# Early prefetch and split of the first two latent-projection weight tiles during the context down-projection, and a reordering of the final down-weight loads

A Trainium2 kernel in raw Bass, reviewed for correctness before it was run.

## The reference

~~~python
import math
import jax, jax.numpy as jnp
from jax import lax
import numpy as np
D_MODEL = 1024
BATCH = 1
SEQ = 1024
DEPTH = 2
GRID_W = 64
CTX_LEN = 256
N_MIXERS = 2
N_HYENA = (DEPTH + 1) // 2
N_MLA = DEPTH // 2
ALPHA = (2.0 * DEPTH) ** 0.25
BETA = (8.0 * DEPTH) ** -0.25
LN_EPS = 1e-6
RMS_EPS = 1e-6
HY_ORDER = 2
HY_EMB = 33
HY_FILT_W = 64
HY_TARGET = 1e-2
HY_FAST = 0.3
HY_SLOW = 1.5
MLA_HEADS = 8
Q_LORA = 384
KV_LORA = 256
QK_NOPE = 128
QK_ROPE = 64
V_DIM = 128
ROPE_BASE = 10000.0
ATTN_SCALE = (QK_NOPE + QK_ROPE) ** -0.5
Q_BLOCK = 128
D_FF = -(-8 * D_MODEL // (3 * 256)) * 256
kernel_name = "hybrid_hyena_mla_dit_block"
def layer_norm(x, g, b):
    xf = x.astype(jnp.float32)
    mu = xf.mean(-1, keepdims=True)
    var = jnp.square(xf - mu).mean(-1, keepdims=True)
    return ((xf - mu) * lax.rsqrt(var + LN_EPS) * g + b).astype(x.dtype)
def rms_norm(x, g):
    xf = x.astype(jnp.float32)
    return (xf * lax.rsqrt(jnp.square(xf).mean(-1, keepdims=True) + RMS_EPS) * g).astype(x.dtype)
def ada(cond, w_mod, b_mod):
    m = jax.nn.silu(cond) @ w_mod + b_mod
    return jnp.split(m[..., None, :], 6, axis=-1)
def swiglu(h, wg, wu, wd):
    return (jax.nn.silu(h @ wg) * (h @ wu)) @ wd
def short_conv(u, w, b):
    L = u.shape[1]
    up = jnp.pad(u, ((0, 0), (1, 1), (0, 0)))
    return up[:, :L] * w[0] + up[:, 1:L + 1] * w[1] + up[:, 2:] * w[2] + b
def hyena_filters(L, fw1, fb1, fw2, fb2, fw3, freq):
    t = jnp.linspace(0.0, 1.0, L, dtype=jnp.float32)[:, None]
    bands = (HY_EMB - 1) // 2
    w = 2.0 * math.pi * jnp.arange(L, dtype=jnp.float32)[:, None] / L
    f = jnp.linspace(1e-4, bands - 1, bands, dtype=jnp.float32)[None, :]
    feats = jnp.concatenate([t, jnp.cos(f * w), -jnp.sin(f * w)], axis=-1)
    hdn = jnp.sin(freq[0] * (feats @ fw1 + fb1))
    hdn = jnp.sin(freq[1] * (hdn @ fw2 + fb2))
    h = (hdn @ fw3).reshape(L, HY_ORDER, 2, D_MODEL)
    deltas = jnp.linspace(math.log(HY_TARGET) / HY_SLOW, math.log(HY_TARGET) / HY_FAST,
                          D_MODEL, dtype=jnp.float32)
    decay = jnp.exp(-t * jnp.abs(deltas))
    return h * decay[:, None, None, :]
def bidir_long_conv(z, h_fwd, h_bwd, bias):
    L = z.shape[1]
    k = jnp.concatenate([h_fwd, jnp.zeros_like(h_fwd[:1]), h_bwd[1:][::-1]], axis=0)
    kf = jnp.fft.rfft(k.astype(jnp.float32), n=2 * L, axis=0)
    zf = jnp.fft.rfft(z.astype(jnp.float32), n=2 * L, axis=1)
    y = jnp.fft.irfft(zf * kf, n=2 * L, axis=1)[:, :L]
    return (y + z.astype(jnp.float32) * bias).astype(z.dtype)
def hyena_mixer(h, w_in, b_in, conv_w, conv_b, fw1, fb1, fw2, fb2, fw3, freq, fbias, w_out, b_out):
    L = h.shape[1]
    u = short_conv(h @ w_in + b_in, conv_w, conv_b)
    x1, x2, v = jnp.split(u, 3, axis=-1)
    filt = hyena_filters(L, fw1, fb1, fw2, fb2, fw3, freq)
    z = v
    for n, gate in enumerate((x1, x2)):
        z = gate * bidir_long_conv(z, filt[:, n, 0], filt[:, n, 1], fbias[n])
    return z @ w_out + b_out
def axial_rope_tables(rows):
    row = jnp.repeat(jnp.arange(rows), GRID_W).astype(jnp.float32)
    col = jnp.tile(jnp.arange(GRID_W), rows).astype(jnp.float32)
    n = QK_ROPE // 4
    inv = ROPE_BASE ** (-jnp.arange(n, dtype=jnp.float32) / n)
    ang = jnp.concatenate([row[:, None] * inv, col[:, None] * inv], axis=-1)
    return jnp.cos(ang), jnp.sin(ang)
def apply_rope(x, cos, sin):
    x1, x2 = jnp.split(x, 2, axis=-1)
    return jnp.concatenate([x1 * cos - x2 * sin, x1 * sin + x2 * cos], axis=-1)
def mla_queries(h, wdq, gq, wuq, rope):
    B, L, _ = h.shape
    q = (rms_norm(h @ wdq, gq) @ wuq).reshape(B, L, MLA_HEADS, QK_NOPE + QK_ROPE)
    q_nope, q_rope = q[..., :QK_NOPE], q[..., QK_NOPE:]
    if rope is not None:
        cos, sin = rope
        q_rope = apply_rope(q_rope, cos[:, None, :], sin[:, None, :])
    return q_nope, q_rope
def mla_keys_values(h, wdkv, gkv, wkr, wuk, wuv, rope):
    B, L, _ = h.shape
    ckv = rms_norm(h @ wdkv, gkv)
    k_nope = (ckv @ wuk).reshape(B, L, MLA_HEADS, QK_NOPE)
    v = (ckv @ wuv).reshape(B, L, MLA_HEADS, V_DIM)
    k_rope = h @ wkr
    if rope is not None:
        cos, sin = rope
        k_rope = apply_rope(k_rope, cos, sin)
    return k_nope, k_rope, v
def attend(qn, qr, kn, kr, v):
    s = jnp.einsum('bqhd,bkhd->bhqk', qn, kn) + jnp.einsum('bqhr,bkr->bhqk', qr, kr)
    p = jax.nn.softmax(s.astype(jnp.float32) * ATTN_SCALE, axis=-1).astype(v.dtype)
    return jnp.einsum('bhqk,bkhd->bqhd', p, v)
def attend_blocks(qn, qr, kn, kr, v):
    B, L, H, _ = qn.shape
    nb = L // Q_BLOCK
    qn_b = jnp.moveaxis(qn.reshape(B, nb, Q_BLOCK, H, QK_NOPE), 1, 0)
    qr_b = jnp.moveaxis(qr.reshape(B, nb, Q_BLOCK, H, QK_ROPE), 1, 0)
    out = lax.map(lambda a: attend(a[0], a[1], kn, kr, v), (qn_b, qr_b))
    return jnp.moveaxis(out, 0, 1).reshape(B, L, H * V_DIM)
def setup_inputs(seed: int = 0) -> dict:
    key = jax.random.key(seed)
    ks = iter(jax.random.split(key, 48))
    def nrm(shape, std):
        return std * jax.random.normal(next(ks), shape, jnp.float32)
    D = D_MODEL
    H = MLA_HEADS
    return {
        "x": nrm((BATCH, SEQ, D), 1.0),
        "c": nrm((BATCH, D), 1.0),
        "ctx": nrm((BATCH, CTX_LEN, D), 1.0),
        "c_ctx": nrm((D,), 1.0),
        "mod_w": nrm((DEPTH, D, 6 * D), 0.5 * D ** -0.5),
        "mod_b": nrm((DEPTH, 6 * D), 0.02),
        "ln_g": 1.0 + nrm((DEPTH, 2, D), 0.02),
        "ln_b": nrm((DEPTH, 2, D), 0.02),
        "hy_w_in": nrm((N_HYENA, D, 3 * D), D ** -0.5),
        "hy_b_in": nrm((N_HYENA, 3 * D), 0.02),
        "hy_conv_w": nrm((N_HYENA, 3, 3 * D), 3 ** -0.5),
        "hy_conv_b": nrm((N_HYENA, 3 * D), 0.02),
        "hy_fw1": nrm((N_HYENA, HY_EMB, HY_FILT_W), HY_EMB ** -0.5),
        "hy_fb1": nrm((N_HYENA, HY_FILT_W), 0.02),
        "hy_fw2": nrm((N_HYENA, HY_FILT_W, HY_FILT_W), HY_FILT_W ** -0.5),
        "hy_fb2": nrm((N_HYENA, HY_FILT_W), 0.02),
        "hy_fw3": nrm((N_HYENA, HY_FILT_W, HY_ORDER * 2 * D), 0.02 * HY_FILT_W ** -0.5),
        "hy_freq": 1.0 + nrm((N_HYENA, 2, HY_FILT_W), 0.02),
        "hy_fbias": nrm((N_HYENA, HY_ORDER, D), 0.5),
        "hy_w_out": nrm((N_HYENA, D, D), BETA * D ** -0.5),
        "hy_b_out": nrm((N_HYENA, D), 0.02),
        "mla_wdq": nrm((N_MLA, D, Q_LORA), D ** -0.5),
        "mla_gq": 1.0 + nrm((N_MLA, Q_LORA), 0.02),
        "mla_wuq": nrm((N_MLA, Q_LORA, H * (QK_NOPE + QK_ROPE)), Q_LORA ** -0.5),
        "mla_wdkv": nrm((N_MLA, D, KV_LORA), D ** -0.5),
        "mla_gkv": 1.0 + nrm((N_MLA, KV_LORA), 0.02),
        "mla_wkr": nrm((N_MLA, D, QK_ROPE), D ** -0.5),
        "mla_wuk": nrm((N_MLA, KV_LORA, H * QK_NOPE), KV_LORA ** -0.5),
        "mla_wuv": nrm((N_MLA, KV_LORA, H * V_DIM), KV_LORA ** -0.5),
        "mla_wo": nrm((N_MLA, H * V_DIM, D), BETA * (H * V_DIM) ** -0.5),
        "ffn_wg": nrm((DEPTH, D, D_FF), D ** -0.5),
        "ffn_wu": nrm((DEPTH, D, D_FF), D ** -0.5),
        "ffn_wd": nrm((DEPTH, D_FF, D), BETA * D_FF ** -0.5),
    }
def reference(x, c, ctx, c_ctx, mod_w, mod_b, ln_g, ln_b,
              hy_w_in, hy_b_in, hy_conv_w, hy_conv_b, hy_fw1, hy_fb1, hy_fw2, hy_fb2,
              hy_fw3, hy_freq, hy_fbias, hy_w_out, hy_b_out,
              mla_wdq, mla_gq, mla_wuq, mla_wdkv, mla_gkv, mla_wkr, mla_wuk, mla_wuv, mla_wo,
              ffn_wg, ffn_wu, ffn_wd):
    B, L, _ = x.shape
    rows = L // GRID_W
    rope = axial_rope_tables(rows)
    xs, cs = x, ctx
    for i in range(DEPTH):
        last = i == DEPTH - 1
        j = i // N_MIXERS
        use_hyena = i % N_MIXERS == 0
        ctx_needed = (not last) or (not use_hyena)
        sh1, sc1, g1, sh2, sc2, g2 = ada(c, mod_w[i], mod_b[i])
        hx = xs * (1.0 + sc1) + sh1
        if ctx_needed:
            csh1, csc1, cg1, csh2, csc2, cg2 = ada(c_ctx, mod_w[i], mod_b[i])
            hc = cs * (1.0 + csc1) + csh1
        if use_hyena:
            hp = (hy_w_in[j], hy_b_in[j], hy_conv_w[j], hy_conv_b[j], hy_fw1[j], hy_fb1[j],
                  hy_fw2[j], hy_fb2[j], hy_fw3[j], hy_freq[j], hy_fbias[j], hy_w_out[j], hy_b_out[j])
            yx = hyena_mixer(hx, *hp)
            yc = None if last else hyena_mixer(hc, *hp)
        else:
            kvp = (mla_wdkv[j], mla_gkv[j], mla_wkr[j], mla_wuk[j], mla_wuv[j])
            qp = (mla_wdq[j], mla_gq[j], mla_wuq[j])
            kc_n, kc_r, vc = mla_keys_values(hc, *kvp, None)
            kx_n, kx_r, vx = mla_keys_values(hx, *kvp, rope)
            qx_n, qx_r = mla_queries(hx, *qp, rope)
            k_n = jnp.concatenate([kc_n, kx_n], axis=1)
            k_r = jnp.concatenate([kc_r, kx_r], axis=1)
            v_all = jnp.concatenate([vc, vx], axis=1)
            yx = attend_blocks(qx_n, qx_r, k_n, k_r, v_all) @ mla_wo[j]
            yc = None
            if not last:
                qc_n, qc_r = mla_queries(hc, *qp, None)
                yc = attend(qc_n, qc_r, kc_n, kc_r, vc).reshape(B, cs.shape[1], MLA_HEADS * V_DIM) @ mla_wo[j]
        xs = layer_norm(ALPHA * xs + g1 * yx, ln_g[i, 0], ln_b[i, 0])
        xs = layer_norm(ALPHA * xs + g2 * swiglu(xs * (1.0 + sc2) + sh2, ffn_wg[i], ffn_wu[i], ffn_wd[i]),
                        ln_g[i, 1], ln_b[i, 1])
        if not last:
            cs = layer_norm(ALPHA * cs + cg1 * yc, ln_g[i, 0], ln_b[i, 0])
            cs = layer_norm(ALPHA * cs + cg2 * swiglu(cs * (1.0 + csc2) + csh2, ffn_wg[i], ffn_wu[i], ffn_wd[i]),
                            ln_g[i, 1], ln_b[i, 1])
    return xs
_drawn_inputs = setup_inputs
def setup_inputs(seed=0):
    import zlib
    import numpy as np
    out = dict(_drawn_inputs(seed))
    spreads = {}
    factors = {'ctx': 8.0,
     'c_ctx': 8.0,
     'mod_b': 6.181,
     'hy_b_in': 8.0,
     'hy_conv_b': 8.0,
     'hy_fw1': 2.973,
     'hy_fb1': 8.0,
     'hy_fb2': 8.0,
     'hy_fw3': 3.112,
     'hy_freq': 8.0,
     'hy_b_out': 8.0,
     'mla_wdq': 7.459,
     'mla_gq': 8.0,
     'mla_wuq': 7.406,
     'mla_gkv': 8.0,
     'mla_wkr': 8.0,
     'mla_wuk': 8.0}
    for name, (base, spread) in spreads.items():
        noise = np.random.default_rng([zlib.crc32(name.encode()), seed]).standard_normal(out[name].shape)
        drawn = base * np.exp(spread * noise) if base else spread * noise
        out[name] = __import__('jax').numpy.asarray(drawn.astype(out[name].dtype))
    for name, factor in factors.items():
        out[name] = (out[name] * factor).astype(out[name].dtype)
    return out
~~~

## The kernel before

This version passed the check below.

Parts that the change does not touch are left out, as marked.

~~~python
from contextlib import ExitStack
import math
import numpy as np
import concourse.bass as bass
from concourse import mybir
F32 = mybir.dt.float32
F32R = mybir.dt.float32r
ACT = mybir.ActivationFunctionType
ALU = mybir.AluOpType
AX_X = mybir.AxisListType.X
P = 128
D = 1024
KD = D // P
L_X = 1024
L_C = 256
T_ALL = L_X + L_C
CHUNKS = {T_ALL: [(0, 512, 0), (512, 512, 0), (1024, 256, 1)], L_X: [(0, 512, 0), (512, 512, 0)]}
D_FF = 2816
NF = D_FF // P
ALPHA = 4.0 ** 0.25
EPS = 1e-6
EMB = 33
FILT = 64
CW = 256
NCH = D // CW
HEADS = 8
NOPE, ROPE, VD = 128, 64, 128
QL, KVL = 384, 256
SCALE = (NOPE + ROPE) ** -0.5
NKT = T_ALL // P
MAGIC = 12582912.0
TURN_MAX = 0.4999999
VEC = {}
# ... lines 34 to 38 left out
NVEC = _at
# ... lines 40 to 43 left out
def dft_constants(L):
    N = 2 * L
    NB = N // P
    S = 64 // NB
# ... lines 48 to 111 left out
def filter_constants(L):
    N = 2 * L
    NB = N // P
# ... lines 115 to 129 left out
def constants():
# ... lines 131 to 136 left out
    col = np.tile(np.arange(64), rows).astype(np.float32)
# ... lines 138 to 165 left out
def build(nc, a, out):
    NBX, NBC = 2 * L_X // P, 2 * L_C // P
    NPOS = P * (NBX + NBC)
    NFC = NPOS // 512
    NBS = (NBX, NBC)
    NIT = NCH + 1
    STEPS = [("K", 0, q) for q in range(4)] + [("Z", 0, 0), ("S", 0, 0)]
# ... lines 173 to 181 left out
    u_dram = nc.dram_tensor("u_scratch", (3 * KD, P, T_ALL), F32, kind="Internal").ap()
    r_dram = nc.dram_tensor("residual_scratch", (P, KD, T_ALL), F32, kind="Internal").ap()
    z_dram = nc.dram_tensor("z_scratch", (KD, P, L_X), F32, kind="Internal").ap()
    t_dram = nc.dram_tensor("hidden_scratch", (7, NF // 2, P, 512), F32, kind="Internal").ap()
    g_dram = nc.dram_tensor("context_hidden_scratch", (NF // 2, P, 512), F32, kind="Internal").ap()
    ctx = ExitStack()
    with ctx:
        def sem(name):
            return ctx.enter_context(nc.semaphore(name))
        def sb(stack, name, shape, dt=F32):
            return stack.enter_context(nc.sbuf_tensor(name, shape, dt))
# ... lines 193 to 246 left out
        NP = NF // 2
        w0 = place("mod_w0", 12, [P, KD, 18 * P])
        gsp = [place(f"gsp{i}", 4 * i, [P, 2, 512], F32R) for i in range(3)]
        R = place("R", 92, [P, KD, T_ALL])
        BLOCK_AT = (12, 28, 44, 60, 76, 132, 148)
        HB = [place(f"HB{i}", k, [P, 2, 4, 512], F32R) for i, k in enumerate(BLOCK_AT)]
        HR = [place(f"HR{i}", k + 8, [P, 4, 512]) for i, k in enumerate(BLOCK_AT)]
# ... lines 254 to 257 left out
        sum_a = place("sum_a", 196, [P, T_ALL])
        rstd, rstd_x1 = place("rstd", 201, [P, 512]), place("rstd_x1", 60, [P, 512])
        gc = [R[:, 4 + i, 512:L_X] for i in range(2)]
        sq_x0, sq_cx, sq_x1 = place("sq_x0", 12, [P, KD, 512]), place("sq_cx", 0, [P, KD, 256]), place("sq_x1", 132, [P, KD, 512])
        rst = place("rst", 76, [P, KD, 512])
        G11, G22, G21, G12 = (R[:, 2 * i:2 * i + 2, L_X:T_ALL] for i in range(4))
        gt = [R[:, j, 512:L_X] for j in range(4)]
        traw = place("traw", 12, [P, 4, 512])
        wdh = [place(f"wdh{i}", 20 + 4 * i, [P, 2, 512], F32R) for i in range(3)]
        tsp = [place(f"tsp{i}", 32 + 4 * i, [P, 2, 512], F32R) for i in range(3)]
        wd = [place(f"wd{i}", k, [P, NP, 512]) for i, k in enumerate((44, 164, 66, 132))]
        sum_b = place("sum_b", 186, [P, T_ALL])
        sq_d = [place("sq_d0", 44, [P, KD, 512]), place("sq_d1", 168, [P, KD, 512])]
        cwr = [place(f"cwr{i}", k, [P, D]) for i, k in enumerate((191, 195, 132, 136, 164))]
        cwh = [place(f"cwh{i}", k, [P, 2, D], F32R) for i, k in enumerate((0, 140, 148))]
        gcr = [place(f"gcr{i}", k, [P, 512]) for i, k in enumerate((199, 184, 160))]
        gcs = [place(f"gcs{i}", k, [P, 2, 512], F32R) for i, k in enumerate((8, 156))]
        HsM = place("HsM", 12, [P, KD, 2, T_ALL], F32R)
        HsMr = place("HsMr", 12, [P, KD, 2, T_ALL])
        sq_m = place("sq_m", 132, [P, KD, 256])
        krt, cq, ckv = place("krt", 164, [P, T_ALL]), place("cq", 169, [P, 3, L_X]), place("ckv", 191, [P, 2, T_ALL])
        dup, identm = place("dup", 181, [P, P]), place("identm", 181.5, [P, P])
        cs = place("cs", 186, [P, T_ALL])
        MIX_CHUNK = ((12, 28, 512), (60, 44, 512), (76, 84, 256))
        mix_hi = [place(f"mix_hi{c}", hi, [P, KD, n], F32R) for c, (hi, lo, n) in enumerate(MIX_CHUNK)]
        mix_lo = [place(f"mix_lo{c}", lo, [P, KD, n], F32R) for c, (hi, lo, n) in enumerate(MIX_CHUNK)]
        mix_raw = [place(f"mix_raw{c}", lo, [P, KD, n]) for c, (hi, lo, n) in enumerate(MIX_CHUNK)]
        mring_w = [place(f"mix_w_raw{i}", 2 * i, [P, 4, P]) for i in range(6)]
        keep_hi = [place(f"keep_hi{m}", 132 + 8 * m, [P, KD, P], F32R) for m in range(KD)]
        keep_lo = [place(f"keep_lo{m}", 136 + 8 * m, [P, KD, P], F32R) for m in range(KD)]
        with ExitStack() as s:
# ... lines 289 to 321 left out
        ps = ctx.enter_context(nc.psum_tensor("ps", [P, 8, 512], F32))
        def col(name, i=0):
            return vecs[:, VEC[name] + i:VEC[name] + i + 1]
        def cols(name, i, n):
            return vecs[:, VEC[name] + i:VEC[name] + i + n]
        def mod(layer, which, k, c):
# ... lines 328 to 340 left out
        class Stream:
            raw = [sem(f"ring_w{i}_loaded") for i in range(2)]
            hi, lo = sem("ring_w_high"), sem("ring_w_split")
            def __init__(self, name, base, loads):
                self.t0, self.base, self.loads = 0, base, loads
                self.full = sem(f"{name}_chunk_done")
# ... lines 347 to 362 left out
        class Wino:
# ... lines 364 to 371 left out
            csilu, chid, cstored = sem("context_silu_ready"), sem("context_hidden_ready"), sem("context_hidden_stored")
            def __init__(self, l, weights, blocks, loads, norm_x0, norm_x1):
                self.l, self.n0, self.n1 = l, norm_x0, norm_x1
                self.order = ((7,) if l == 0 else ()) + (0, 1, 2, 3, 4, 5, 6)
# ... lines 376 to 400 left out
        DOWN_SUM_AT = {"S1": 12, "S2": 14, "S4": 19, "S3": 30}
        DOWN_SUMS = sorted(((w, kt) for w in DOWN_SUM_AT for kt in range(NP)),
                           key=lambda x: (DOWN_SUM_AT[x[0]] + x[1], ("S1", "S2", "S4", "S3").index(x[0])))
        W_IN, W_OUT, W_LAT = 24, KD, 15
        CTX_W = 2 * (W_IN + W_OUT) + (16 + 7) * NP
# ... lines 406 to 408 left out
        NAT, CROSS = (0, 1, 2, 3), (0, 2, 1, 3)
# ... lines 410 to 418 left out
        GC_LOADS = [len(range(i, NP, 3)) for i in range(3)]
# ... lines 420 to 423 left out
        GC_AT = [RAW0[0][i] + 16 * (NP + (2, 0, 1)[i]) for i in range(3)]
        CW_AT = (48, 48, 48, 32, 16)
# ... lines 426 to 430 left out
        WR_AT = (0,) * 4 + (24 * (NCH + 4),) * 2
        s_yhi, s_ylo = sem("mixer_output_high"), sem("mixer_output_split")
        O_AT = 3 * KD
        s_rsp = sem("residual_spilled")
        s_rld = [sem(f"residual_half{i}_reloaded") for i in range(2)]
        SPILLED = (80, 160)
# ... lines 437 to 475 left out
        s_m0 = sem("row_max_raw")
        def wtile(w, m):
            return w[bass.ds(m, 1)].rearrange("o p k n -> (o p) k n")
        def loops(eng, n, body):
# ... lines 480 to 495 left out
        def split_hi(act, sm, t, h, C, first):
            act.wait_ge(sm.raw[h], (t + (sm.t0 + 1)) * 16)
            if not first:
                act.wait_ge(sm.full, (t * 2 + (h - 1)) * C)
            act.activation(whi[h][:], wraw[h][:], ACT.Copy).then_inc(sm.hi, 1)
        def split_lo(dve, sm, t, h):
            dve.wait_ge(sm.hi, t * 2 + (2 * sm.t0 + h + 1))
            dve.tensor_tensor(wlo[h][:], wraw[h][:], whi[h][:].bitcast(F32), ALU.subtract).then_inc(sm.lo, 1)
        def stream_act_begin(act, sm):
            for h in range(2):
# ... lines 506 to 509 left out
        def stream_act(act, sm, tiles, T, evac, unroll=False):
            C = len(CHUNKS[T])
# ... lines 512 to 529 left out
        def run(eng, n, body, unroll):
# ... lines 531 to 533 left out
            else:
                loops3(eng, n, body)
        def mm3(pe, o, wh, wl, xh, xl, start, stop, onto=False):
            pe.matmul(o, wh, xh, start=start, stop=False, skip_group_check=onto)
            pe.matmul(o, wh, xl, start=False, stop=False, skip_group_check=onto)
            return pe.matmul(o, wl, xh, start=False, stop=stop, skip_group_check=onto)
        def stream_pe(pe, sm, tiles, X, T, before=None, per_k=None):
            C = len(CHUNKS[T])
            def body(i, first):
                for j in range(2):
                    for h in range(2):
                        pe.wait_ge(sm.lo, i * 4 + (2 * sm.t0 + 2 * j + h + 1))
                        for c, (t0, n, _) in enumerate(CHUNKS[T]):
                            if first and j == 0 and h == 0 and before:
# ... lines 548 to 559 left out
        def tile_done(sm, i, j, c, C):
            return (i * 4 + (2 * j + 1)) * C + (c + 1)
        def tile_load(sp, sm, t, src):
            for h in range(2):
                if t:
                    sp.wait_ge(sm.lo, sm.base + 2 * t + h - 1)
                sp.dma_start(wraw[h][:], src[:, 4 * h:4 * h + 4, :]).then_inc(sm.raw[h], 16)
        def tile_high(act, sm, t):
            for h in range(2):
                act.wait_ge(sm.raw[h], 16 * (sm.loads + t + 1))
                if t:
                    act.wait_ge(sm.full, 2 * t + h - 1)
                act.activation(whi[h][:], wraw[h][:], ACT.Copy).then_inc(sm.hi, 1)
        def tile_low(dve, sm, t, h):
            dve.wait_ge(sm.hi, sm.base + 2 * t + h + 1)
            dve.tensor_tensor(wlo[h][:], wraw[h][:], whi[h][:].bitcast(F32), ALU.subtract).then_inc(sm.lo, 1)
        def tile_pe(pe, sm, t, n, x, ready):
            for h in range(2):
                pe.wait_ge(sm.lo, sm.base + 2 * t + h + 1)
                if t >= 2 and h == 0:
                    pe.wait_ge(sm.free[t % 2], t // 2)
                for k in range(4 * h, 4 * h + 4):
                    ready(k)
                    hi, lo = x(k)
                    mm = mm3(pe, bank(t % 2, n), whi[h][:, k % 4, :], wlo[h][:, k % 4, :], hi, lo, k == 0, k == KD - 1)
                mm.then_inc(sm.full, 1)
        def mean(pe, L, S, b):
            pe.wait_ge(s_sum, L.sums)
            pe.matmul(bank(b, L.n_), ones[:], S[:, L.cols], start=True, stop=True).then_inc(L.mu, 1)
        def var(pe, L, sq, b):
            for h in range(4):
                pe.wait_ge(L.sq, 4 * L.ci + h + 1)
                for k in range(2):
                    mm = pe.matmul(bank(b, L.n_), ones[:], sq[:, 2 * h + k, :], start=(h == 0 and k == 0), stop=(h == 3 and k == 1))
                mm.then_inc(L.var, 1)
        def centre(dve, L, b):
            dve.wait_ge(L.mu, L.ci + 1)
            for h in L.order:
                r = R[:, 2 * h:2 * h + 2, L.cols]
                mu = bank(b, L.n_).unsqueeze(1).to_broadcast([P, 2, L.n_])
                dve.tensor_tensor(r, r, mu, ALU.subtract).then_inc(L.d, 1)
        def squares(act, L, sq):
            for i, h in enumerate(L.order):
                act.wait_ge(L.d, 4 * L.ci + i + 1)
                act.activation(sq[:, 2 * i:2 * i + 2, :], R[:, 2 * h:2 * h + 2, L.cols], ACT.Square).then_inc(L.sq, 1)
        def deviation(act, L, b):
            act.wait_ge(L.var, 4 * L.ci + 4)
            if L.ci:
                act.wait_ge(L.n, 4 * L.ci)
            act.activation(L.rstd[:, 0:L.n_], bank(b, L.n_), ACT.Sqrt, bias=eps_t[:]).then_inc(L.std, 1)
        def inverse(dve, L):
            dve.wait_ge(L.std, L.ci + 1)
            dve.reciprocal(L.rstd[:, 0:L.n_], L.rstd[:, 0:L.n_]).then_inc(L.rs, 1)
        def normed(dve, L):
            dve.wait_ge(L.rs, L.ci + 1)
            dve.wait_ge(L.sq, 4 * L.ci + 4)
            for h in L.order:
                r = R[:, 2 * h:2 * h + 2, L.cols]
                dve.tensor_tensor(r, r, L.rstd[:, 0:L.n_].unsqueeze(1).to_broadcast([P, 2, L.n_]), ALU.mult).then_inc(L.n, 1)
        def modulated(act, L, k, dst):
            act.wait_ge(L.n, L.normed_at(k // 2))
# ... lines 621 to 626 left out
        def first_half_act(act, L, ks):
            for k in ks:
                act.wait_ge(L.r, L.RES + k + 1)
                modulated(act, L, k, R[:, k, 0:512])
                act.wait_ge(L.ht, L.HT + k + 1)
                act.activation(HB[k // 4][:, 0, k % 4, :], R[:, k, 0:512], ACT.Copy).then_inc(L.hi, 1)
        def first_half_residual(dve, L, ks):
            for k in ks:
# ... lines 635 to 642 left out
        def context_act(act, L, ks):
            for k in ks:
                modulated(act, L, k, hcr[:, k, :])
                act.wait_ge(L.ht, L.HT + k + 1)
                act.activation(hc[:, 0, k, :], hcr[:, k, :], ACT.Copy).then_inc(L.hi, 1)
                residual(act, L, k, R[:, k, L.cols])
        def context_dve(dve, L, ks):
# ... lines 650 to 652 left out
        SECOND_KS = (0, 4, 1, 5, 2, 6, 3, 7)
# ... lines 654 to 659 left out
        def token_sums(dve, w):
            dve.wait_ge(s_rsp, 128 if w.l else 48)
            for j in range(4):
# ... lines 663 to 665 left out
                dve.wait_ge(w.n1.ht, w.n1.HT + 2 * j + 2)
                dve.wait_ge(w.hs, base + 1)
                dve.tensor_tensor(HR[2][:, j, :], HR[6][:, j, :], HR[4][:, j, :], ALU.subtract).then_inc(w.hs, 1)
                dve.wait_ge(w.hs, base + 2)
                dve.tensor_tensor(HR[5][:, j, :], R[:, 4 + j, 0:512], HR[2][:, j, :], ALU.subtract).then_inc(w.hs, 1)
                if j >= 2:
# ... lines 672 to 676 left out
        def block_high(act, w, i, j):
            act.wait_ge(w.hs, w.HS + {2: 3 * j + 2, 3: 12 + j + 1, 4: 12, 5: 12, 6: 16}[i])
            act.activation(HB[i][:, 0, j, :], HR[i][:, j, :], ACT.Copy).then_inc(w.xhi, 1)
        def block_low(dve, w, i, j):
            dve.wait_ge(w.xhi, w.block_at(i, j))
# ... lines 682 to 697 left out
        MIX = (p_out, p_wo)
        MIX_FIRST = ((3, 0, 1, 2, 4, 5, 6, 7), (3, 4, 5, 0, 1, 2, 6, 7))
        MIX_LAST = (6, 7, 4, 5, 3, 0, 1, 2)
# ... lines 701 to 710 left out
        def mix_load(sp, l, t):
            for h in range(2):
                j = 2 * t + h
                if j >= 6:
                    sp.wait_ge(MIX[l].lo, MIX[l].base + j - 5)
                sp.dma_start(mring_w[mix_slot(j)][:], wtile(a["w_out" if l == 0 else "w_o"], MIX_FIRST[l][t])[:, 4 * h:4 * h + 4, :]
                             ).then_inc(s_wr[mix_slot(j)], 16)
        def mix_high(act, l, t):
            m = MIX_FIRST[l][t]
            for h in range(2):
                j = 2 * t + h
                act.wait_ge(s_wr[mix_slot(j)], mix_loaded(l, j))
                act.activation(keep_hi[m][:, 4 * h:4 * h + 4, :], mring_w[mix_slot(j)][:], ACT.Copy).then_inc(MIX[l].hi, 1)
        def mix_low(dve, l, t):
            m = MIX_FIRST[l][t]
            for h in range(2):
                j = 2 * t + h
                dve.wait_ge(MIX[l].hi, MIX[l].base + j + 1)
                dve.tensor_tensor(keep_lo[m][:, 4 * h:4 * h + 4, :], mring_w[mix_slot(j)][:],
                                  keep_hi[m][:, 4 * h:4 * h + 4, :].bitcast(F32), ALU.subtract).then_inc(MIX[l].lo, 1)
        def mix_x_at(l, c, k):
            return l * 3 * KD + {0: 0, 2: KD, 1: (2 - l) * KD}[c] + k + 1
        def mix_x_raw(l, c, k):
            return oT[:, c, k, :] if l else mix_raw[c][:, k, :]
        def mix_x_high(act, l, c, ks):
            for k in ks:
                act.activation(mix_hi[c][:, k, :], mix_x_raw(l, c, k), ACT.Copy).then_inc(s_yhi, 1)
        def mix_x_low(dve, l, c, ks):
            for k in ks:
# ... lines 740 to 742 left out
        def mix_bank(t, n):
            return bank(2 + t % 2, n)
        def mix_pe(pe, l, t, middle=lambda: None):
            sm = MIX[l]
            c, m = mix_at(l, t)
            n = CHUNKS[T_ALL][c][1]
            for h in range(2):
                if t < KD:
                    pe.wait_ge(sm.lo, sm.base + 2 * t + h + 1)
                if t >= 2 and h == 0:
                    pe.wait_ge(sm.free[t % 2], t // 2)
# ... lines 754 to 862 left out
        W_SLOT = {7: 2, 0: 0, 1: 1, 2: 0, 3: 0, 4: 2, 5: 3, 6: 1}
        W_FREED = {0: 3, 2: 4, 3: 5, 1: 6}
        BANK_OF = (0, 1, 0, 2, 0, 2, 0)
        BEGINS = (True, True, False, True, False, False, False)
        def half(ap):
            return ap.rearrange("p (a b) -> p a b", a=2)
        def gu_load(sp, w, n, s_):
            for q in range(2):
                if n:
                    sp.wait_ge(w.lo, w.W + w.unit(n - 1, W_FREED[s_], q) + 1)
                sp.dma_start(graw[:, q, s_, :], a["w_gu"][w.l, n, q, s_]).then_inc(w.raw[q][s_], 16)
        def gu_sync(sp, w):
            def store(n, what, src, i):
                sp.wait_ge(w.hid, w.hid_at(n, what))
                sp.dma_start(half(t_dram[i, n]), src).then_inc(w.stored, 16)
            for n in range(NP):
                more = n + 1 < NP
                if more:
                    gu_load(sp, w, n + 1, 0)
                else:
                    sp.wait_ge(w.stored, w.ST + 16 * 3 * n)
                store(n, "11", G11, 0)
                if more:
                    gu_load(sp, w, n + 1, 2)
                    gu_load(sp, w, n + 1, 3)
                else:
                    down_first(sp, w)
                store(n, "22", G22, 6)
                if more:
                    gu_load(sp, w, n + 1, 1)
                else:
                    down_second(sp, w)
                store(n, "21", G21, 1)
                if not more:
                    down_third(sp, w)
                if w.l == 0:
                    sp.wait_ge(w.chid, n + 1)
                    sp.dma_start(g_dram[n], gc[n % 2]).then_inc(w.cstored, 16)
                if not more:
                    for v in range(4, 7):
                        hidden_load(sp, w, v)
                for j, (what, i) in enumerate((("T1", 4), ("T2", 2), ("T3", 3), ("T4", 5))):
                    sp.wait_ge(w.hid, w.hid_at(n, what))
                    sp.dma_start(t_dram[i, n], gt[j]).then_inc(w.tstored, 16)
        def gu_split_hi(act, w, U):
            n, i, q = w.at(U)
            if i in (0, 1, 5, 7):
                act.wait_ge(w.raw[q][W_SLOT[i]], w.RAW[q][W_SLOT[i]] + 16 * (n + 1))
            else:
                act.wait_ge(w.wsum, w.wsum_at(n, q, {2: "S2", 3: "S3", 4: "S1", 6: "S4"}[i]))
            if U >= 3:
                act.wait_ge(w.done, w.DONE + U - 2)
            elif U == 0:
                act.wait_ge(w.lo, w.W)
            act.activation(gsp[U % 3][:, 0, :], graw[:, q, W_SLOT[i], :], ACT.Copy).then_inc(w.hi, 1)
        def gu_sums(dve, w, n, q, first):
            g = [graw[:, q, s_, :] for s_ in range(4)]
            if first:
                for s_ in (2, 3):
                    dve.wait_ge(w.raw[q][s_], w.RAW[q][s_] + 16 * (n + 1))
                dve.tensor_tensor(g[2], g[2], g[3], ALU.add).then_inc(w.wsum, 1)
                dve.wait_ge(w.wsum, w.wsum_at(n, q, "S1"))
# ... lines 925 to 928 left out
        def gu_split_lo(dve, w, U):
# ... lines 930 to 935 left out
            dve.tensor_tensor(gsp[U % 3][:, 1, :], graw[:, q, W_SLOT[i], :], gsp[U % 3][:, 0, :].bitcast(F32), ALU.subtract
                              ).then_inc(w.lo, 1)
        def gu_bank(i, q):
            return bank(3 * q + BANK_OF[i])
        def context_bank(i, q):
            return ps[:, 6 + q, (0 if i < 2 else 256):(256 if i < 2 else 512)]
        def gu_pe(pe, w):
            Lc, L1 = norms[0, 2], w.n1
            for U in range(w.units):
                n, i, q = w.at(U)
                pe.wait_ge(w.lo, w.W + U + 1)
                if n and i == 0 and q == 0:
                    pe.wait_ge(w.silu, w.SILU + 4 * n)
# ... lines 949 to 986 left out
        def gu_act(act, w):
# ... lines 988 to 991 left out
            for U in range(w.units):
                n, i, q = w.at(U)
                if i == 0 or i == 3:
# ... lines 995 to 998 left out
                    act.wait_ge(w.done, w.DONE + U + 1)
                    act.activation(kept[:, q, 0, :], gu_bank(i, q), ACT.Copy).then_inc(w.kept, 1)
                elif i == 2:
                    if q == 1:
# ... lines 1003 to 1006 left out
                    act.wait_ge(w.done, w.DONE + U + 1)
                    act.activation(kept[:, q, 1, :], gu_bank(i, q), ACT.Copy).then_inc(w.kept, 1)
                elif q == 1 and i in (4, 5):
                    act.wait_ge(w.blk, w.blk_at(n, i, 0))
# ... lines 1011 to 1101 left out
        D_HALF = ((0, 0), (0, 0), (1, 0), (1, 1), (1, 1), (1, 0), (0, 1))
        D_FINAL = (1, 4, 5, 6)
# ... lines 1104 to 1137 left out
        def down_high(act, w, v):
# ... lines 1139 to 1155 left out
            act.wait_ge(w.raw[1][v % 4], w.RAW[1][v % 4] + 16 * (NP + v // 4 + 1))
            act.activation(tsp[v % 3][:, 0, :], traw[:, v % 4, :], ACT.Copy).then_inc(w.xhi, 1)
        def down_split(dve, w, v):
            i, kt = v // NP, v % NP
            for what, k in DOWN_SUMS:
                if DOWN_SUM_AT[what] + k == v:
                    g = [wd[s_][:, k, :] for s_ in range(4)]
                    if what == "S1":
                        dve.wait_ge(w.raw[0][3], w.RAW[0][3] + 16 * (NP + 2))
                        dve.tensor_tensor(g[2], g[2], g[3], ALU.add).then_inc(w.wsum, 1)
                    elif what == "S2":
# ... lines 1167 to 1174 left out
            dve.tensor_tensor(wdh[v % 3][:, 1, :], wd[W_SLOT[i]][:, kt, :], wdh[v % 3][:, 0, :].bitcast(F32), ALU.subtract
                              ).then_inc(w.lo, 1)
            dve.wait_ge(w.xhi, w.X + 20 + v + 1)
            dve.tensor_tensor(tsp[v % 3][:, 1, :], traw[:, v % 4, :], tsp[v % 3][:, 0, :].bitcast(F32), ALU.subtract
# ... lines 1179 to 1190 left out
        def down_dve(dve, w, count):
# ... lines 1192 to 1194 left out
            L = norms[2 * w.l + 1, 0]
# ... lines 1196 to 1208 left out
        def down_pe(pe, w):
            L = norms[2 * w.l + 1, 0]
            for v in range(7 * NP):
                i, kt = v // NP, v % NP
                pe.wait_ge(w.lo, w.W + w.units + v + 1)
                pe.wait_ge(w.xlo, w.X + 20 + v + 1)
                for mp in range(4):
# ... lines 1216 to 1235 left out
        def cd_weight_load(sp, w, s):
            if s >= 5:
                sp.wait_ge(w.lo, CTX_W + s - 4)
            sp.dma_start(cwr[s % 5][:], a["w_dc"][cd_f(s)]).then_inc(s_x[s % 5], 16)
        def cd_hidden_load(sp, w, n):
            if n >= 3:
                sp.wait_ge(w.xlo, w.X + 20 + 7 * NP + n - 2)
            sp.dma_start(gcr[n % 3][:], g_dram[n]).then_inc(w.raw[0][n % 3], 16)
        def context_down_sync(sp, w):
            sp.wait_ge(w.cstored, 16 * NP)
            cd_weight_load(sp, w, 0)
            cd_hidden_load(sp, w, 0)
            cd_weight_load(sp, w, 1)
            sp.wait_ge(w.lo, CTX_W)
            sp.wait_ge(w.xlo, w.X + 20 + 7 * NP)
            sp.wait_ge(w.full, w.FULL + 28)
# ... lines 1252 to 1256 left out
        def cd_high(act, w, s):
# ... lines 1258 to 1261 left out
            if s >= 3:
                act.wait_ge(s_cd, s - 2)
            act.activation(cwh[s % 3][:, 0, :], cwr[s % 5][:], ACT.Copy).then_inc(w.hi, 1)
            if s % 2 == 0:
                act.wait_ge(w.raw[0][n % 3], GC_AT[n % 3] + 16 * (n // 3 + 1))
                if n >= 2:
                    act.wait_ge(s_cd, 2 * n - 2)
                act.activation(gcs[n % 2][:, 0, :], gcr[n % 3][:], ACT.Copy).then_inc(w.xhi, 1)
        def cd_low(dve, w, s):
            n = s // 2
            dve.wait_ge(w.hi, CTX_W + s + 1)
            dve.tensor_tensor(cwh[s % 3][:, 1, :], cwr[s % 5][:], cwh[s % 3][:, 0, :].bitcast(F32), ALU.subtract).then_inc(w.lo, 1)
            if s % 2 == 0:
                dve.wait_ge(w.xhi, w.X + 20 + 7 * NP + n + 1)
# ... lines 1276 to 1278 left out
        def context_down_pe(pe, w):
            L = norms[1, 1]
            pe.wait_ge(L.std, 4)
            for s in range(NF):
                n = s // 2
                pe.wait_ge(w.lo, CTX_W + s + 1)
                pe.wait_ge(w.xlo, w.X + 20 + 7 * NP + n + 1)
                o = slice(256 * (s % 2), 256 * (s % 2) + 256)
                for m in range(KD):
# ... lines 1288 to 1290 left out
                    if s == NF - 1:
                        mm.then_inc(s_cdone, 1)
                if s < NF - 1:
                    mm.then_inc(s_cd, 1)
                if s == 2:
                    mean(pe, L, sum_b, 0)
                if s == 8:
                    var(pe, L, sq_d[1], 1)
        def norm_high(act, L, ks):
            for k in ks:
                modulated(act, L, k, HsMr[:, k, 1, L.cols])
                act.wait_ge(L.ht, L.HT + k + 1)
                act.activation(HsM[:, k, 0, L.cols], HsMr[:, k, 1, L.cols], ACT.Copy).then_inc(L.hi, 1)
        def norm_low(dve, L, ks):
            for k in ks:
# ... lines 1306 to 1324 left out
        def context_down_dve(dve, w, count):
# ... lines 1326 to 1330 left out
                    cd_low(dve, w, s + 2)
                if s == 0:
                    inverse(dve, L0)
                if s == 2:
                    normed(dve, L0)
                if s in (4, 5, 6, 7):
                    norm_low(dve, L0, range(2 * s - 8, 2 * s - 6))
                if s == 6:
                    centre(dve, L1, 0)
                if s == 11:
                    inverse(dve, L1)
                if s == 12:
                    normed(dve, L1)
                if s in (14, 15, 16, 17):
                    norm_low(dve, L1, range(2 * s - 28, 2 * s - 26))
            for m in range(KD):
                r = R[:, m, L_X:T_ALL]
                dve.wait_ge(s_cdone, 2 * (m // 2) + 2)
                add_out(dve, r, cd_bank(m), mod(0, 5, m, 1), s_cadd)
                dve.wait_ge(s_cadd, m + 1)
                add_sum(dve, count, sum_b[:, L_X:T_ALL], r)
        LATENT_TILES = [(c, m) for c in range(2) for m in range(6)] + [(2, m) for m in (3, 4, 5)]
        RMS_AT = {6: 0, 8: 1, 12: 2, 14: 3}
        RMS_BANK, KROPE_BANK = (2, 3, 6, 7, 2), (5, 0, 1)
        def latent_place(t):
            c, m = LATENT_TILES[t]
            t0, n, _ = CHUNKS[T_ALL][c]
            return cq[:, m, t0:t0 + n] if m < 3 else ckv[:, m - 3, t0:t0 + n] if m < 5 else krt[:, t0:t0 + n]
        def rms_parts():
            parts = []
            for c in range(3):
                for lat, K, dim, g in ((cq, 3, QL, "gq"), (ckv, 2, KVL, "gkv")):
                    if c < 2 or lat is ckv:
                        parts.append((lat, K, dim, g, *CHUNKS[T_ALL][c][0:2]))
            return parts
        RMS = rms_parts()
        RMS_Q = [0, 3, 5, 8, 10, 12]
        RMS_LAST = (2, 4, 8, 10, 13)
        def rms_squares(act, i):
            lat, K, dim, _, t0, n = RMS[i]
            for t in (RMS_LAST[i] - 1, RMS_LAST[i]):
                act.wait_ge(p_mla.free[t % 2], t // 2 + 1)
            for k in range(K):
                q = RMS_Q[i] + k
# ... lines 1375 to 1386 left out
                q = RMS_Q[i] + k
                pe.wait_ge(s_msq, q + 1)
                pe.matmul(bank(RMS_BANK[i], n), ones[:], msq[q % 2][:, 0:n], start=(k == 0), stop=(k == K - 1)).then_inc(s_mms, 1)
        def rms_scale(dve, i):
            lat, K, _, gname, t0, n = RMS[i]
            dve.wait_ge(s_mst, i + 1)
            if i:
                dve.wait_ge(s_mn, RMS_Q[i])
            dve.reciprocal(mrs[:, 0:n], mst[:, 0:n]).then_inc(s_mrs, 1)
            dve.wait_ge(s_mrs, i + 1)
            for k in range(K):
                x = lat[:, k, t0:t0 + n]
                dve.scalar_tensor_tensor(out=x, in0=x, scalar=col(gname, k), in1=mrs[:, 0:n],
                                         op0=ALU.mult, op1=ALU.mult).then_inc(s_mn, 1)
        def latents_sync(sp):
            sp.wait_ge(s_cdone, KD)
            for t, (c, m) in enumerate(LATENT_TILES):
                tile_load(sp, p_mla, t, wtile(a["w_lat"], m))
                if t == 5:
                    sp.wait_ge(norms[1, 1].var, 4 * norms[1, 1].ci + 4)
                    sp.wait_ge(norms[1, 2].mu, norms[1, 2].ci + 1)
                    for dst, name in ((cs, "k_cs"), (dup, "k_dup"), (identm, "k_ident")):
                        sp.dma_start(dst[:], a[name]).then_inc(s_ml, 16)
            sp.wait_ge(p_mla.free[0], 8)
            sp.wait_ge(p_mla.free[1], 7)
        def latents_pe(pe):
            Lc = norms[1, 2]
            for t, (c, m) in enumerate(LATENT_TILES):
                L = norms[1, c]
                def ready(k):
                    if t in (0, 6, 12):
                        pe.wait_ge(L.h, L.H + k + 1)
                tile_pe(pe, p_mla, t, L.n_, lambda k: (HsM[:, k, 0, L.cols], HsM[:, k, 1, L.cols]), ready)
                if t == 1:
                    mean(pe, Lc, sum_b, 4)
                if t == 4:
                    var(pe, Lc, sq_m, 5)
                if t in RMS_AT:
                    rms_pe(pe, RMS_AT[t])
            rms_pe(pe, 4)
            pe.wait_ge(s_ml, 48)
            pe.wait_ge(p_mla.free[0], 8)
            pe.wait_ge(p_mla.free[1], 7)
            for c, (t0, n, _) in enumerate(CHUNKS[T_ALL]):
                pe.wait_ge(s_krt, c + 1)
                pe.matmul(bank(KROPE_BANK[c], n), dup[:], krt[:, t0:t0 + n], start=True, stop=True).then_inc(s_kkf, 1)
        def latents_act(act):
            Lc = norms[1, 2]
            act.wait_ge(s_cdone, KD)
            tile_high(act, p_mla, 0)
            for t in range(W_LAT):
                if t + 1 < W_LAT:
                    tile_high(act, p_mla, t + 1)
                act.wait_ge(p_mla.full, 2 * t + 2)
                act.activation(latent_place(t), bank(t % 2, CHUNKS[T_ALL][LATENT_TILES[t][0]][1]), ACT.Copy
                               ).then_inc(p_mla.free[t % 2], 1)
                if t == 2:
                    squares(act, Lc, sq_m)
                if t == 4:
                    deviation(act, Lc, 5)
                if t == 5:
                    norm_high(act, Lc, range(KD))
                if t in RMS_AT:
                    rms_root(act, RMS_AT[t])
                if t in (5, 6, 11, 12, 14):
                    rms_squares(act, {5: 0, 6: 1, 11: 2, 12: 3, 14: 4}[t])
            rms_root(act, 4)
        def latents_dve(dve):
            Lc = norms[1, 2]
            dve.wait_ge(s_cdone, KD)
            tile_low(dve, p_mla, 0, 0)
            tile_low(dve, p_mla, 0, 1)
            for t in range(W_LAT):
                if t + 1 < W_LAT:
                    tile_low(dve, p_mla, t + 1, 0)
                    tile_low(dve, p_mla, t + 1, 1)
                if t == 1:
                    centre(dve, Lc, 4)
                if t == 4:
                    inverse(dve, Lc)
                    normed(dve, Lc)
                if t == 5:
                    norm_low(dve, Lc, range(KD))
                if t in (7, 9, 13):
                    rms_scale(dve, RMS_AT[t - 1])
                if t == 14:
                    rms_scale(dve, 3)
                if t in (8, 12):
                    krope_terms(dve, t // 12)
            krope_terms(dve, 2)
            rms_scale(dve, 4)
        def krope_terms(dve, c):
            t0, n, _ = CHUNKS[T_ALL][c]
            t = (5, 11, 14)[c]
            dve.wait_ge(s_ml, 48)
            dve.wait_ge(p_mla.free[t % 2], t // 2 + 1)
            dve.tensor_tensor(krt[:, t0:t0 + n], krt[:, t0:t0 + n], cs[:, t0:t0 + n], ALU.mult).then_inc(s_krt, 1)
        def series(it):
            return int(it == NCH)
        WALK = []
        A_END, B_END = {}, {}
# ... lines 1488 to 1511 left out
        N_Z = n["z"]
        SETS_B = (4, 2)
        SETS_C, SETS_D, SETS_S = ((4, 2), (0, 6)), ((6, 0), (4, 2)), ((6, 4), (4, 6))
        QUARTERS = [(r, c) for c in range(2) for r in range(2)]
        KA_AT, KB_AT, ZB_AT, K_DONE = [], [], [], [0] * (2 * NCH)
# ... lines 1517 to 1552 left out
        PROJ_Q = [(k, c) for k in "qr" for c in range(2)]
        PROJ_K = [("k", c) for c in range(3)]
# ... lines 1555 to 1565 left out
        USES = {last: head_uses(last) for last in (False, True)}
        FIRST_USES = PROJ_Q + PROJ_K
        NU = len(USES[False])
        high = lambda uses: sum(kind not in "ro" for kind, _ in uses)
        NU_HI = high(USES[False])
# ... lines 1571 to 1581 left out
        V_TILES = [(0, 4), (4, 4), (8, 2)]
# ... lines 1583 to 1586 left out
        def _(sp):
# ... lines 1588 to 1596 left out
            def load_w_in(t, h):
                sp.dma_start(wraw[h][:], wtile(a["w_in"], t)[:, 4 * h:4 * h + 4, :]).then_inc(p_in.raw[h], 16)
            for k in range(KD):
                if k == len(xt):
# ... lines 1601 to 1610 left out
            def body(i, first):
                for j in range(2):
                    for h in range(2):
                        if not (first and j == 0):
                            sp.wait_ge(p_in.lo, i * 4 + (2 * j + h - 1))
                            load_w_in(i * 2 + j, h)
                    if not first:
# ... lines 1618 to 2304 left out
        def _(dve):
# ... lines 2306 to 2414 left out
            LAST_MODS = [(t, c) for t in range(6) for c in range(2)]
# ... lines 2416 to 2431 left out
            MODULATED = {(2, 3): (0, 0, 3), (3, 3): (1, 1, 0), (4, 3): (2, 1, 3)}
# ... lines 2433 to 2631 left out
def kernel(**inputs):
# ... lines 2633 to 2635 left out
    def tiles(w, m=P):
        K, M = w.shape
# ... lines 2638 to 2678 left out
    for name, v in arrays.items():
        v = np.ascontiguousarray(v)
        feed[f"in_{name}"] = v
        aps[name] = nc.dram_tensor(f"in_{name}", v.shape, mybir.dt.from_np(v.dtype), kind="ExternalInput").ap()
    out = nc.dram_tensor("out_x", (P, KD, L_X), F32, kind="ExternalOutput").ap()
# ... lines 2684 to 2688 left out
~~~

## The change

The latent projections used to start cold: their first weight tile was loaded, split and multiplied only after the context down-projection had finished. This version loads tiles 0 and 1 into raw slots the down-projection has already released. Tile 0 is split into the freed `cwh[1]` space, and tile 1 into the normal ring once the ring is free, so TensorE can go straight from one phase to the next. It also issues the small hidden loads 4 to 6 ahead of `down_third`, so that larger weight transfers do not hold them back.

~~~diff
--- before.py
+++ after.py
@@ -269,8 +269,10 @@
         sum_b = place("sum_b", 186, [P, T_ALL])
         sq_d = [place("sq_d0", 44, [P, KD, 512]), place("sq_d1", 168, [P, KD, 512])]
         cwr = [place(f"cwr{i}", k, [P, D]) for i, k in enumerate((191, 195, 132, 136, 164))]
         cwh = [place(f"cwh{i}", k, [P, 2, D], F32R) for i, k in enumerate((0, 140, 148))]
+        lat_raw = [place(f"lat_raw{i}", k, [P, KD, P]) for i, k in enumerate((132, 136))]
+        lat_hi, lat_lo = place("lat_hi", 140, [P, KD, P], F32R), place("lat_lo", 144, [P, KD, P], F32R)
         gcr = [place(f"gcr{i}", k, [P, 512]) for i, k in enumerate((199, 184, 160))]
         gcs = [place(f"gcs{i}", k, [P, 2, 512], F32R) for i, k in enumerate((8, 156))]
         HsM = place("HsM", 12, [P, KD, 2, T_ALL], F32R)
         HsMr = place("HsMr", 12, [P, KD, 2, T_ALL])
@@ -572,17 +574,18 @@
                 act.activation(whi[h][:], wraw[h][:], ACT.Copy).then_inc(sm.hi, 1)
         def tile_low(dve, sm, t, h):
             dve.wait_ge(sm.hi, sm.base + 2 * t + h + 1)
             dve.tensor_tensor(wlo[h][:], wraw[h][:], whi[h][:].bitcast(F32), ALU.subtract).then_inc(sm.lo, 1)
-        def tile_pe(pe, sm, t, n, x, ready):
+        def tile_pe(pe, sm, t, n, x, ready, parts):
             for h in range(2):
                 pe.wait_ge(sm.lo, sm.base + 2 * t + h + 1)
                 if t >= 2 and h == 0:
                     pe.wait_ge(sm.free[t % 2], t // 2)
                 for k in range(4 * h, 4 * h + 4):
                     ready(k)
                     hi, lo = x(k)
-                    mm = mm3(pe, bank(t % 2, n), whi[h][:, k % 4, :], wlo[h][:, k % 4, :], hi, lo, k == 0, k == KD - 1)
+                    wh, wl = parts(t, h)
+                    mm = mm3(pe, bank(t % 2, n), wh[:, k % 4, :], wl[:, k % 4, :], hi, lo, k == 0, k == KD - 1)
                 mm.then_inc(sm.full, 1)
         def mean(pe, L, S, b):
             pe.wait_ge(s_sum, L.sums)
             pe.matmul(bank(b, L.n_), ones[:], S[:, L.cols], start=True, stop=True).then_inc(L.mu, 1)
@@ -892,16 +895,15 @@
                     gu_load(sp, w, n + 1, 1)
                 else:
                     down_second(sp, w)
                 store(n, "21", G21, 1)
-                if not more:
-                    down_third(sp, w)
                 if w.l == 0:
                     sp.wait_ge(w.chid, n + 1)
                     sp.dma_start(g_dram[n], gc[n % 2]).then_inc(w.cstored, 16)
                 if not more:
                     for v in range(4, 7):
                         hidden_load(sp, w, v)
+                    down_third(sp, w)
                 for j, (what, i) in enumerate((("T1", 4), ("T2", 2), ("T3", 3), ("T4", 5))):
                     sp.wait_ge(w.hid, w.hid_at(n, what))
                     sp.dma_start(t_dram[i, n], gt[j]).then_inc(w.tstored, 16)
         def gu_split_hi(act, w, U):
@@ -1342,17 +1344,38 @@
                 if s == 12:
                     normed(dve, L1)
                 if s in (14, 15, 16, 17):
                     norm_low(dve, L1, range(2 * s - 28, 2 * s - 26))
+            lat_low(dve, 0)
             for m in range(KD):
+                if m == 4:
+                    lat_low(dve, 1)
                 r = R[:, m, L_X:T_ALL]
                 dve.wait_ge(s_cdone, 2 * (m // 2) + 2)
                 add_out(dve, r, cd_bank(m), mod(0, 5, m, 1), s_cadd)
                 dve.wait_ge(s_cadd, m + 1)
                 add_sum(dve, count, sum_b[:, L_X:T_ALL], r)
         LATENT_TILES = [(c, m) for c in range(2) for m in range(6)] + [(2, m) for m in (3, 4, 5)]
         RMS_AT = {6: 0, 8: 1, 12: 2, 14: 3}
         RMS_BANK, KROPE_BANK = (2, 3, 6, 7, 2), (5, 0, 1)
+        def lat_high(act, t):
+            for h in range(2):
+                act.wait_ge(p_mla.raw[h], 16 * (p_mla.loads + t + 1))
+                if t == 0:
+                    act.wait_ge(s_cd, NF - 2)
+                else:
+                    act.wait_ge(s_cdone, KD)
+                act.activation(lat_hi[:, 4 * h:4 * h + 4, :] if t == 0 else whi[h][:], lat_raw[t][:, 4 * h:4 * h + 4, :], ACT.Copy
+                               ).then_inc(p_mla.hi, 1)
+        def lat_low(dve, t):
+            for h in range(2):
+                hi, lo = (lat_hi[:, 4 * h:4 * h + 4, :], lat_lo[:, 4 * h:4 * h + 4, :]) if t == 0 else (whi[h][:], wlo[h][:])
+                dve.wait_ge(p_mla.hi, p_mla.base + 2 * t + h + 1)
+                dve.tensor_tensor(lo, lat_raw[t][:, 4 * h:4 * h + 4, :], hi.bitcast(F32), ALU.subtract).then_inc(p_mla.lo, 1)
+        def lat_parts(t, h):
+            if t == 0:
+                return lat_hi[:, 4 * h:4 * h + 4, :], lat_lo[:, 4 * h:4 * h + 4, :]
+            return whi[h], wlo[h]
         def latent_place(t):
             c, m = LATENT_TILES[t]
             t0, n, _ = CHUNKS[T_ALL][c]
             return cq[:, m, t0:t0 + n] if m < 3 else ckv[:, m - 3, t0:t0 + n] if m < 5 else krt[:, t0:t0 + n]
@@ -1398,11 +1421,20 @@
                 x = lat[:, k, t0:t0 + n]
                 dve.scalar_tensor_tensor(out=x, in0=x, scalar=col(gname, k), in1=mrs[:, 0:n],
                                          op0=ALU.mult, op1=ALU.mult).then_inc(s_mn, 1)
         def latents_sync(sp):
+            for t in range(2):
+                sp.wait_ge(Stream.lo, CTX_W + NF - 4 + t)
+                for h in range(2):
+                    sp.dma_start(lat_raw[t][:, 4 * h:4 * h + 4, :], wtile(a["w_lat"], LATENT_TILES[t][1])[:, 4 * h:4 * h + 4, :]
+                                 ).then_inc(p_mla.raw[h], 16)
             sp.wait_ge(s_cdone, KD)
             for t, (c, m) in enumerate(LATENT_TILES):
-                tile_load(sp, p_mla, t, wtile(a["w_lat"], m))
+                if t == 2:
+                    for h in range(2):
+                        sp.dma_start(wraw[h][:], wtile(a["w_lat"], m)[:, 4 * h:4 * h + 4, :]).then_inc(p_mla.raw[h], 16)
+                elif t > 2:
+                    tile_load(sp, p_mla, t, wtile(a["w_lat"], m))
                 if t == 5:
                     sp.wait_ge(norms[1, 1].var, 4 * norms[1, 1].ci + 4)
                     sp.wait_ge(norms[1, 2].mu, norms[1, 2].ci + 1)
                     for dst, name in ((cs, "k_cs"), (dup, "k_dup"), (identm, "k_ident")):
@@ -1415,9 +1447,9 @@
                 L = norms[1, c]
                 def ready(k):
                     if t in (0, 6, 12):
                         pe.wait_ge(L.h, L.H + k + 1)
-                tile_pe(pe, p_mla, t, L.n_, lambda k: (HsM[:, k, 0, L.cols], HsM[:, k, 1, L.cols]), ready)
+                tile_pe(pe, p_mla, t, L.n_, lambda k: (HsM[:, k, 0, L.cols], HsM[:, k, 1, L.cols]), ready, lat_parts)
                 if t == 1:
                     mean(pe, Lc, sum_b, 4)
                 if t == 4:
                     var(pe, Lc, sq_m, 5)
@@ -1431,12 +1463,12 @@
                 pe.wait_ge(s_krt, c + 1)
                 pe.matmul(bank(KROPE_BANK[c], n), dup[:], krt[:, t0:t0 + n], start=True, stop=True).then_inc(s_kkf, 1)
         def latents_act(act):
             Lc = norms[1, 2]
-            act.wait_ge(s_cdone, KD)
-            tile_high(act, p_mla, 0)
+            lat_high(act, 0)
+            lat_high(act, 1)
             for t in range(W_LAT):
-                if t + 1 < W_LAT:
+                if 1 <= t < W_LAT - 1:
                     tile_high(act, p_mla, t + 1)
                 act.wait_ge(p_mla.full, 2 * t + 2)
                 act.activation(latent_place(t), bank(t % 2, CHUNKS[T_ALL][LATENT_TILES[t][0]][1]), ACT.Copy
                                ).then_inc(p_mla.free[t % 2], 1)
@@ -1452,13 +1484,10 @@
                     rms_squares(act, {5: 0, 6: 1, 11: 2, 12: 3, 14: 4}[t])
             rms_root(act, 4)
         def latents_dve(dve):
             Lc = norms[1, 2]
-            dve.wait_ge(s_cdone, KD)
-            tile_low(dve, p_mla, 0, 0)
-            tile_low(dve, p_mla, 0, 1)
             for t in range(W_LAT):
-                if t + 1 < W_LAT:
+                if 1 <= t < W_LAT - 1:
                     tile_low(dve, p_mla, t + 1, 0)
                     tile_low(dve, p_mla, t + 1, 1)
                 if t == 1:
                     centre(dve, Lc, 4)
~~~

## The check

The check is the build for the chip, then a run in the instruction-level simulator with its race detector on. The run must end, and the outputs must be finite and agree with the reference within bounds. The ways it can end:

A. it passes
B. a data race: two accesses to the same memory (SBUF, PSUM or DRAM) that nothing orders, a PSUM bank conflict among them
C. a semaphore race: a wait that different increments can meet, or an increment or clear that is not ordered with a wait and can change what the wait sees
D. deadlock or hang: instructions wait on each other for ever, whether the build finds the cycle, the simulator stops, or the run times out
E. NaN or inf turns up in an output or on the way
F. wrong values: finite, but they differ from the reference by more than the check allows
G. a read of memory that was never written or still holds another tile's data, or an access out of bounds
H. the build refuses the kernel: no space, an operand or instruction that the hardware rules do not allow, or a check of the builder such as low-precision accumulation
I. the chip stops the program with an error

## The review, before the run

**Slots reused for the raw tiles.** `lat_raw` at 132 and 136 is exactly `cwr[2]` and `cwr[3]`, 4 KiB each.
- With NF = 22, their last uses are s = 17 and s = 18. `cd_low(s)` brings `lo` to `CTX_W + s + 1`.
- `sp.wait_ge(Stream.lo, CTX_W + NF - 4 + t)` asks for CTX_W+18 and CTX_W+19, which is correct. `cd_low` follows `cd_high`, so both readers are covered.
- `sq_m` (132..140) is written at t == 2, after `full >= 6`. That implies `lat_low(1)` has finished. Safe.

**Slots reused for the split tile 0.** `lat_hi` and `lat_lo` cover 140..148, which is `cwh[1]`. Its last use is s = 19, and `act.wait_ge(s_cd, NF - 2)` waits for 20 completed steps. Safe.

**Ring.** `lat_high(1)` and the tile 2 `wraw` load both wait for `s_cdone >= KD`, as the old tile 0 did. `tile_high(2)` waits for `full >= 3 + h`, and `tile_load(3)` for `lo >= base + 5 + h`. Both counts are right.

**PSUM.** Tiles 0 and 1 use banks 0 and 1, whose last readers were `centre(dve, L1, 0)` and L1's deviation. Both precede the `hi`/`lo` handshake. `mean` and `var` already used these banks while the context sums were open, so those sums lie elsewhere. Lc's mean in bank 4 still waits on `s_sum`.

**Deadlock.** `lat_low(0)` sits before the adds and needs only the loads and `s_cd`. `lat_low(1)` at m == 4 needs `s_cdone`, which TensorE raises without waiting for an add. No cycle is visible there.

**`down_third` move.** `hidden_load(4..6)` should need only that hidden tiles 0 to 2 have been consumed, and these use `wd[0]`. The third load follows the last product, and by the slot layout it should bring weights wanted from v = 11 onward. Its body is not shown, so some risk of a hang remains.

**Shapes and types.** Slices, F32R outputs and bitcasts match the existing split code. `tile_pe` gains an argument, and its visible caller passes it.

**Load semaphores: the least trusted place.** `latents_sync` issues tile 0 half h and tile 1 half h on the same `p_mla.raw[h]`.
- Between them SP waits only for `Stream.lo >= CTX_W + 19`, which is `cd_low(18)`. That does not depend on tile 0's DMA, so both transfers can be in flight.
- ScalarE then waits in `lat_high(0)` for `16 * (p_mla.loads + 1)`. With B = 16·loads, the wait is for B+16 while two DMAs add up to B+32.
- Tile 1's increments, or a mix of both, can meet that wait before tile 0's half has landed.
- The same gap follows at tile 2. SP issues it on `raw[h]` after `s_cdone` alone, while `lat_high(1)` waits for B+32. Tile 1's arrival does not order that issue, so tile 2 can supply the missing counts.

The Trainium skill's DMA: Bandwidth & Descriptors page says completion is not FIFO per issuing engine, and that each in-flight slot needs its own semaphore.

The old `tile_load` kept one transfer per semaphore: `sp.wait_ge(sm.lo, sm.base + 2 * t + h - 1)` proved the previous load had been consumed. The visible rings do the same with `s_x[s % 5]`, `w.raw[q][s_]` and `s_wr[mix_slot(j)]`. The new path drops that wait for tiles 1 and 2. A detector that does not treat one queue's DMAs as ordered reports this even if the simulated timing gives right data.

Numerics are unchanged.

Chances: A 21%, B 6%, C 61%, D 6%, E 1%, F 1%, G 2%, H 2%, I 0%.

Forecast: C.

## The result

The version failed with a semaphore race.

~~~text
SemaphoreRace: Activation (I-4730) waits for semaphore $128 ring_w0_loaded >= 400, which can be met by SP (I-871) (incremented it to 400) and also by SP (I-874) (incremented it to 416): on hardware the wait may pass after either.
~~~

## The repair

A later version passed the same check. Against the failing version:

~~~diff
--- before.py
+++ after.py
@@ -1419,24 +1419,27 @@
             dve.wait_ge(s_mrs, i + 1)
             for k in range(K):
                 x = lat[:, k, t0:t0 + n]
                 dve.scalar_tensor_tensor(out=x, in0=x, scalar=col(gname, k), in1=mrs[:, 0:n],
                                          op0=ALU.mult, op1=ALU.mult).then_inc(s_mn, 1)
         def latents_sync(sp):
             for t in range(2):
                 sp.wait_ge(Stream.lo, CTX_W + NF - 4 + t)
                 for h in range(2):
+                    if t:
+                        sp.wait_ge(p_mla.hi, p_mla.base + h + 1)
                     sp.dma_start(lat_raw[t][:, 4 * h:4 * h + 4, :], wtile(a["w_lat"], LATENT_TILES[t][1])[:, 4 * h:4 * h + 4, :]
                                  ).then_inc(p_mla.raw[h], 16)
             sp.wait_ge(s_cdone, KD)
             for t, (c, m) in enumerate(LATENT_TILES):
                 if t == 2:
                     for h in range(2):
+                        sp.wait_ge(p_mla.hi, p_mla.base + 2 + h + 1)
                         sp.dma_start(wraw[h][:], wtile(a["w_lat"], m)[:, 4 * h:4 * h + 4, :]).then_inc(p_mla.raw[h], 16)
                 elif t > 2:
                     tile_load(sp, p_mla, t, wtile(a["w_lat"], m))
                 if t == 5:
                     sp.wait_ge(norms[1, 1].var, 4 * norms[1, 1].ci + 4)
                     sp.wait_ge(norms[1, 2].mu, norms[1, 2].ci + 1)
                     for dst, name in ((cs, "k_cs"), (dup, "k_dup"), (identm, "k_ident")):
                         sp.dma_start(dst[:], a[name]).then_inc(s_ml, 16)
             sp.wait_ge(p_mla.free[0], 8)
~~~

## Which parts matter

Each of these was run through the same check:

- only the part of the repair at lines 1428 to 1428 (from `sp.dma_start(lat_raw[t][:, 4 * h:4 * h + 4, :], wtile(a["w_lat"], LATE`) of the failing version: failed with a semaphore race, as before
- only the part of the repair at lines 1434 to 1434 (from `sp.dma_start(wraw[h][:], wtile(a["w_lat"], m)[:, 4 * h:4 * h + 4, :]).`) of the failing version: failed with a semaphore race, as before

## Why

The fault is in the new opening of `latents_sync`. Its loop issues, for `t in range(2)`, a load of tile t half h with `.then_inc(p_mla.raw[h], 16)`. Both tiles' loads of one half use one semaphore, although they go to different buffers.

The only wait between tile 0's loads and tile 1's is `sp.wait_ge(Stream.lo, CTX_W + NF - 4 + t)`. With NF = 22 this is CTX_W+19, which `cd_low` reaches at s = 18. It proves that `cwr[3]` is free. It does not prove that tile 0 has landed, or that ScalarE has passed its wait on tile 0.

ScalarE's wait in `lat_high` is `16 * (p_mla.loads + t + 1)`. `p_in` loads W_IN = 24 tiles into the ring, one half of each on each semaphore. If `p_mla.loads` is 24 (its line is left out), tile 0 waits for 16 · 25 = 400, and tile 1's load brings the count to 416. These are the numbers in the message: `ring_w0_loaded >= 400`, met by one SP instruction "incremented it to 400" and by a later one "incremented it to 416".

The order of events is as follows.
1. SP issues tile 0's two halves, passes the `Stream.lo` wait and issues tile 1's first half.
2. ScalarE waits for 400 on `raw[0]`.
3. Both transfers may be in flight, so increments of either can carry the count to 400.
4. The later `act.wait_ge(s_cd, NF - 2)` delays the split but does not depend on either load.

The same gap stands one tile later. At `t == 2` SP loads `wraw[h]` on `raw[h]` after `sp.wait_ge(s_cdone, KD)` alone. `lat_high` for tile 1 waits for the next count, 16 higher, and nothing has shown that this wait has passed. From t = 3 on, `tile_load` waits for the previous tile's low half on `sm.lo`, so the gap does not recur.

The repair adds two waits.
- `sp.wait_ge(p_mla.hi, p_mla.base + h + 1)` holds tile 1's half h until ScalarE has split tile 0's half h. ScalarE increments `hi` only after passing the wait on `raw[h]`, so tile 1's increments cannot meet it.
- `sp.wait_ge(p_mla.hi, p_mla.base + 2 + h + 1)` does the same for tile 2 against tile 1.

These waits put a real order between the loads, so they cure the fault and do not merely silence the check. The price is overlap: each half of tile 1's load now starts after ScalarE has split the same half of tile 0, which is after 20 steps counted on `s_cd`.

Both lines are needed. Each was run alone and the check still failed with a semaphore race. That fits two separate gaps, although the messages of those runs are not printed.

The move of `down_third`, the `lat_raw`, `lat_hi` and `lat_lo` placements, `lat_parts` and the new order on VectorE are untouched by the repair. They stand in the version that passed, so they are not the cause.

A separate load semaphore for each half of each prefetched tile, with the counts of the later tiles adjusted, should also remove the ambiguity and keep tile 1's early load. This is not run. The evidence does not show whether any value came out wrong before the checker stopped.

## On a chip

It could do harm. The Trainium skill's page DMA: Bandwidth & Descriptors says that increments of a later transfer can fill the count for an earlier one sharing its semaphore, with stale data observed on trn2, so ScalarE could split part of a weight tile before it has landed. The later waits on `s_cd` and `s_cdone` may give the loads some time without ordering them, and nothing shown tells how often the fault would strike here.

## The review in hindsight

The forecast and the cause were right. The deciding step was to ask what SP's wait between the two loads proves: "Between them SP waits only for `Stream.lo >= CTX_W + 19`, which is `cd_low(18)`. That does not depend on tile 0's DMA". From there "the wait is for B+16 while two DMAs add up to B+32" gives the tool's pair of 400 and 416, with B = 384.

The review also named the second gap: "SP issues it on `raw[h]` after `s_cdone` alone". The runs of the two parts confirm that this gap needs its own wait. The comparison with `tile_load`, whose wait the new path drops, pointed at what the repair restores, though the repair uses `hi` where `tile_load` uses `lo`.

The 6% for a hang rested on the `down_third` move. That move remains in the passing version. The printed code shows no real flaw in the argument.

## What to carry to other kernels

When a prefetch gives a second transfer its own buffer, check whether it still shares the first one's load semaphore. A wait that proves the destination is free does not prove that the consumer has passed its wait on the previous load. Before each new load on that semaphore, look for a wait that follows from the previous load having been consumed. Check every place where a loop's usual wait was bypassed: here two places lacked it, and mending either one alone did not pass.
